# A change to a kernel

A Trainium2 kernel in Tile. Each change is traced through the code before it is run; then its result is given, and at the end why.

## The inputs

From the reference program:

~~~python
D_MODEL = 1024
BATCH = 1
SEQ = 256
DEPTH = 1
DEC_BATCH = 1
DEC_SEQ = 2048
PAST_LEN = 128
GLA_HEADS = 4
GLA_WIDTH = D_MODEL // 2
GLA_DV = GLA_WIDTH // GLA_HEADS
GLA_DK = GLA_DV // 2
GLA_KWIDTH = GLA_HEADS * GLA_DK
GLA_GATE_RANK = 16
GLA_GATE_TAU = 16.0
GLA_CHUNK = 64
SGU_HEADS = 4
SGU_WIDTH = D_MODEL // 4
SGU_HEAD_DIM = SGU_WIDTH // SGU_HEADS
SGU_CHUNK = 128
POOL_WINDOWS = (2, 4, 8, 16)
POOL_GROUPS = len(POOL_WINDOWS)
POOL_WIDTH = D_MODEL // 4
POOL_GROUP_DIM = POOL_WIDTH // POOL_GROUPS
MIX_WIDTH = GLA_WIDTH + SGU_WIDTH + POOL_WIDTH
D_FF = ((8 * D_MODEL // 3 + 127) // 128) * 128
EPS = 1e-6
IN_PARTS = (GLA_KWIDTH, GLA_KWIDTH, GLA_WIDTH, GLA_WIDTH, 2 * GLA_GATE_RANK,
            SGU_WIDTH, SGU_WIDTH, POOL_WIDTH)
IN_WIDTH = sum(IN_PARTS)
IN_SPLITS = tuple(int(s) for s in np.cumsum(IN_PARTS)[:-1])
kernel_name = "hybrid_gla_sgu_pool_encoder"
_first_inputs = setup_inputs
_narrow_inputs = setup_inputs
~~~

The reference program's inputs, by name, type and shape:

~~~text
x_prompt: float32 [1, 256, 1024]
x_sample: float32 [1, 2048, 1024]
norm1_g: float32 [1, 1024]
w_in: float32 [1, 1024, 2336]
gla_gate_w2: float32 [1, 2, 16, 256]
gla_gate_b: float32 [1, 2, 256]
gla_norm_g: float32 [1, 512]
sgu_ln_g: float32 [1, 256]
sgu_ln_b: float32 [1, 256]
sgu_w: float32 [1, 4, 128, 128]
sgu_b: float32 [1, 4, 128]
pool_w: float32 [1, 4, 64, 64]
pool_scale: float32 [1, 256]
w_o: float32 [1, 1024, 1024]
norm2_g: float32 [1, 1024]
w_ffn_in: float32 [1, 1024, 5632]
conv_w: float32 [1, 3, 2816]
conv_b: float32 [1, 2816]
w_ffn_out: float32 [1, 2816, 1024]
norm_f: float32 [1024]
~~~

## The kernel

This version passes the check below. Parts that the changes do not touch are left out, as marked.

~~~python
import heapq
from contextlib import ExitStack
import numpy as np
import concourse.bass as bass
import concourse.tile as tile
from concourse import mybir
from concourse._compat import with_exitstack
F32 = mybir.dt.float32
F32R = mybir.dt.float32r
U8 = mybir.dt.uint8
AF = mybir.ActivationFunctionType
ALU = mybir.AluOpType
PSUM = bass.MemoryType.PSUM
DRAM = bass.MemoryType.DRAM
P = 128
D = 1024
KD = D // P
S_SAMPLE = 2048
S_PROMPT = 256
T = S_SAMPLE + S_PROMPT
NT = T // P
DFF = 2816
NJ = DFF // P
EPS = 1e-6
W1C = 1312
W2C = 1024
NRAW = 4
NAO = 4
NR = 8
ND = 6
NT1 = 6
NRG = 2
NX = 4
AB = dict(acc=2, sq=1, hh=2, rb=1)
HG = 6
PG = 1
HW1 = 656
NVX = 2
TX = (4, 0, 3, 1)
PA = 8
S2 = (8, 2, 1)
FG = (6, 3, 4, 8, 2, 1)
FF = (4, 2, 4, 3, 2, 0)
GD0 = (2, 2, 2, 5, 2, 2)
GF0 = (0, 1, 1, 2, 1, 1)
GD1 = (2, 2, 2, 2, 2, 2)
GF1 = (1, 1, 1, 2, 1, 4)
HP = (5, 3, 3, 3)
XG = 30
BORDER = ((0, 2, 13), (1, 2, 16), (2, 2, 19), (3, 2, 22), (0, 0, 42), (0, 1, 45), (1, 0, 48), (1, 1, 52),
          (2, 0, 56), (2, 1, 60), (3, 0, 64), (3, 1, 68), (0, 3, 78), (1, 3, 82), (2, 3, 86), (3, 3, 90))
BM = (12, 9, 1, 6, 3)
MAN = ("DVE", "Activation", "Pool", "SP")
G1 = (0, 512, 896, 1312)
PARTS = (3, 3, 3, 3, 3, 3, 4)
NU = max(PARTS)
NUT = 8
CW = 388
C_ID = 0
C_TF = 128
C_TB = 256
C_MF = 384
C_MB = 512
C_IW = 640
C_EL = 642
C_ER = 658
C_N = 674
V_G1 = 0
V_SO = 8
V_G2 = 16
V_NF = 24
V_SB = 32
V_CW = 36
V_CB = V_CW + 3 * NJ
V_N = V_CB + NJ
CH = 384
BLOCKS = [
    [[(0, S_SAMPLE, t + CH, CH)], [(0, S_SAMPLE, t, CH)]] for t in (S_SAMPLE - 2 * CH, S_SAMPLE - 4 * CH)
] + [
    [[(0, S_SAMPLE, 128, CH)], [(0, S_SAMPLE, 0, 128), (S_SAMPLE, S_PROMPT, 0, S_PROMPT)]],
]
SUPERS = (((13, 3),), ((9, 4),), ((6, 3),), ((2, 4),), ((0, 2), (16, 2)))
EARLY = 2
NAMES = ("A11", "S1", "S2", "S3", "S4", "A12", "A22")
class Pipe:
    def __init__(self):
        self.pos, self.n, self.heap = 0, 0, []
    def add(self, gen, delay=0):
        self.n += 1
        heapq.heappush(self.heap, (self.pos + delay, self.n, gen))
    def step(self):
        at, n, gen = heapq.heappop(self.heap)
        try:
            d = next(gen)
        except StopIteration:
            return
        heapq.heappush(self.heap, (max(at, self.pos) + d, n, gen))
    def tick(self):
        self.pos += 1
        while self.heap and self.heap[0][0] <= self.pos:
            self.step()
    def flush(self):
        while self.heap:
            self.step()
@with_exitstack
def trunk(ctx: ExitStack, tc: tile.TileContext, xT, wa, wb, gw2, gb, rows, wsT, plw, wo, w1, w2, vec, cst, yT):
    nc = tc.nc
    V, SC, GP, TE, SY = nc.vector, nc.scalar, nc.gpsimd, nc.tensor, nc.sync
    const = ctx.enter_context(tc.tile_pool(name="const", bufs=1))
    psp = ctx.enter_context(tc.tile_pool(name="psp", bufs=1, space=PSUM))
    dr = ctx.enter_context(tc.tile_pool(name="dr", bufs=1, space=DRAM))
    ctx.enter_context(tc.manual_schedule(engines={mybir.EngineType.PE}))
    def ps(name):
        return psp.tile([P, 512], F32, tag="ps", name=name, bufs=5)
    def pmt(name):
        return psp.tile([P, 512], F32, tag="pm", name=name, bufs=3)
    def rawt(name):
        return rawp.tile([P, 1024], F32, tag="raw", name=name)
    d_q = [dr.tile([P, 512], F32, name=f"dq{i}") for i in range(NT)]
    d_o = [dr.tile([P, 512], F32, name=f"do{i}") for i in range(NT)]
    d_e = [dr.tile([P, 512], F32, name=f"de{i}") for i in range(NT)]
    d_c = [dr.tile([P, 2, 2, P], F32, name=f"dc{i}") for i in range(NT)]
    d_w = [dr.tile([P, KD, P], F32, name=f"dw{c}") for c in range(KD)]
    tiles_of = [[i for s, n in runs for i in range(s, s + n)] for runs in SUPERS]
    d_x = [dr.tile([P, KD, len(ts) * P], F32, name=f"dx{u}") for u, ts in enumerate(tiles_of)]
    d_h = [dr.tile([P, KD, len(ts) * P], F32, name=f"dh{u}") for u, ts in enumerate(tiles_of[:EARLY])]
    d_b = {(b, kk): dr.tile([P, 7, CW], F32, name=f"db{b}_{kk}") for b in range(1, len(BLOCKS)) for kk in range(4)}
    vc = const.tile([P, V_N], F32, name="vc")
    ident = const.tile([P, P], F32, name="ident")
    ones = const.tile([P, P], F32, name="ones")
    V.memset(ones, 1.0)
    mhalf = const.tile([P, 8], F32, name="mhalf")
    V.memset(mhalf, -0.5)
    rr = const.tile([P, NT], F32, name="rr")
    rh = const.tile([P, NT], F32, name="rh")
    cc = const.tile([P, NT, 4], F32, name="cc")
    r2 = const.tile([P, NT], F32, name="r2")
    def split(hi, lo, src, scale=None, eng=None):
        if scale is None:
            SC.activation(hi, src, AF.Copy)
            (eng or V).tensor_tensor(out=lo, in0=src, in1=hi.bitcast(F32), op=ALU.subtract)
        else:
            SC.activation(hi, src, AF.Copy, scale=scale)
            V.scalar_tensor_tensor(out=lo, in0=src, scalar=scale, in1=hi.bitcast(F32),
                                   op0=ALU.mult, op1=ALU.subtract)
    def mm3(out, lh, ll, rhs_h, rhs_l, first, last):
        TE.matmul(out, lh, rhs_h, start=first, stop=False)
        TE.matmul(out, lh, rhs_l, start=False, stop=False)
        TE.matmul(out, ll, rhs_h, start=False, stop=last)
    h4 = lambda t_: t_.rearrange("p (h d) -> p h d", h=4)
    v4 = lambda t_: t_.rearrange("p (h e d) -> p h e d", h=4, e=2)
    pipe, hpipe, opipe, hjobs = Pipe(), Pipe(), Pipe(), []
    SC.preload_act_table_set("natural_log_exp_and_others")
    pre = {}
    def pool(name, bufs, side=None):
        return tc.alloc_tile_pool(name=name, bufs=bufs, side=side, reuse_waits="tile")
    rawp = pool("rawp", NRAW)
    swp = pool("swp", 1)
    cs = swp.tile([P, C_N], F32, name="cs")
    tri = swp.tile([P, 2, P], F32R, name="tri")
    msk = swp.tile([P, 2, P], U8, name="msk")
    xpool = pool("xpool", 2)
    vx = pool("vx", 1)
    vk = [vx.tile([P, 2, W2C], F32R, name=f"vk{k}") for k in range(NVX)]
    def wbload(k):
        pre[k] = rawt("rawb")
        SY.dma_start(out=pre[k], in_=wb[k])
    def w2prep(k):
        split(vk[k][:, 0], vk[k][:, 1], pre[k], vc[:, V_G1 + k:V_G1 + k + 1])
        if k + NRAW < KD:
            wbload(k + NRAW)
    def w2early(k):
        w2prep(k)
        return
        yield
    if True:
        w1p = pool("s1w", 1)
        wp = w1p
        s1p = pool("s1", 2, "right")
        sp = s1p
        wh = [wp.tile([P, 2, W1C], F32R, name=f"wk{k}") for k in range(KD)]
        XW = 16 + P
        PAD = 8
        xs, post = {}, {}
        def load1(i):
            xt = xpool.tile([P, KD, P], F32, tag="xt", name="xt")
            SY.dma_start(out=xt, in_=xT[i])
            xs[i] = [xt]
        def prep1(i):
            xt = xs[i][0]
            xh = xpool.tile([P, KD, P], F32R, tag="xh", name="xh")
            xl = xpool.tile([P, KD, P], F32R, tag="xl", name="xl")
            if i:
                split(xh, xl, xt)
            else:
                for k in range(0, KD, 4):
                    split(xh[:, k:k + 4], xl[:, k:k + 4], xt[:, k:k + 4])
                    if not k:
                        yield
            sq = sp.tile([P, KD, P], F32, tag="sq", name="sq", bufs=1)
            SC.activation(sq, xt, AF.Square)
            GP.tensor_tensor(out=sq[:, 0:4], in0=sq[:, 0:4], in1=sq[:, 4:8], op=ALU.add)
            GP.tensor_tensor(out=sq[:, 0:2], in0=sq[:, 0:2], in1=sq[:, 2:4], op=ALU.add)
            GP.tensor_tensor(out=sq[:, 0], in0=sq[:, 0], in1=sq[:, 1], op=ALU.add)
            xs[i] = (xh, xl, sq)
        xt = xpool.tile([P, KD, P], F32, tag="xt", name="xt")
        xs[0] = [xt]
        SY.dma_start(out=xt[:, 0:4], in_=xT[0][:, 0:4])
        SY.dma_start(out=vc, in_=vec)
        first = prep1(0)
        next(first)
        for k in range(KD):
            for c0, c1 in ((0, HW1), (HW1, W1C)):
                raw = rawt("rawa")
                SY.dma_start(out=raw[:, 0:c1 - c0], in_=wa[k][:, c0:c1])
                split(wh[k][:, 0, c0:c1], wh[k][:, 1, c0:c1], raw[:, 0:c1 - c0], vc[:, V_G1 + k:V_G1 + k + 1])
            if k == 0:
                SY.dma_start(out=xt[:, 4:8], in_=xT[0][:, 4:8])
                load1(1)
                next(first, None)
            if k == 1:
                next(prep1(1), None)
        SY.dma_start(out=cs, in_=cst)
        SY.dma_start(out=ident, in_=cst[:, C_ID:C_ID + P])
        V.tensor_copy(tri[:, 0, :], cs[:, C_TF:C_TF + P])
        V.tensor_copy(tri[:, 1, :], cs[:, C_TB:C_TB + P])
        V.tensor_copy(msk[:, 0, :], cs[:, C_MF:C_MF + P])
        V.tensor_copy(msk[:, 1, :], cs[:, C_MB:C_MB + P])
        zr = rawt("zr")[0:98]
        for r in range(3):
            SY.dma_start(out=zr[32 * r:32 * r + 32, 0:512], in_=gw2)
        SY.dma_start(out=zr[96:98, 0:512], in_=gb)
        zw = sp.tile([98, 512], F32R, name="zw", bufs=1)
        SC.activation(zw, zr[:, 0:512], AF.Copy)
        V.tensor_tensor(out=zw[32:64], in0=zr[32:64, 0:512], in1=zw[32:64].bitcast(F32), op=ALU.subtract)
        zl = sp.tile([98, 512], F32R, tag="qd", name="zl", bufs=1)
        V.tensor_tensor(out=zl[96:98], in0=zr[96:98, 0:512], in1=zw[96:98].bitcast(F32), op=ALU.subtract)
        SY.dma_start(out=zw[97:98].bitcast(F32), in_=zl[97:98].bitcast(F32))
        pw = sp.tile([P, 2, P], F32, name="pw", bufs=1)
        SY.dma_start(out=pw, in_=plw)
        NZ = 1
        af = [sp.tile([P, 512], F32, name=f"af{i}", bufs=1) for i in range(NZ)]
        ab = [sp.tile([P, 512], F32, name=f"ab{i}", bufs=1) for i in range(NZ)]
        for t_ in af + ab:
            GP.memset(t_, 0.0)
        lrs = [sp.tile([98, P], F32R, name=f"lrs{i}", bufs=1) for i in range(NZ)]
        for t_ in lrs:
            GP.memset(t_[96:98].bitcast(F32), 1.0)
        def stat1(i):
            pss = ps("pss")
            TE.matmul(pss[:, 0:1], xs[i][2][:, 0], ones[:, 0:1], start=True, stop=True)
            ms = sp.tile([P, 1], F32, tag="ms", name="ms")
            V.tensor_scalar(out=ms, in0=pss[:, 0:1], scalar1=1.0 / D, scalar2=EPS, op0=ALU.mult, op1=ALU.add)
            GP.tensor_tensor(out=rr[:, i:i + 1], in0=ms, in1=mhalf[:, 0:1], op=ALU.pow)
            GP.tensor_scalar(out=rh[:, i:i + 1], in0=rr[:, i:i + 1], scalar1=0.5, scalar2=None, op0=ALU.mult)
        def evac1(i, p1, pm, g):
            c0, c1 = G1[g], G1[g + 1]
            SC.activation(p1[:, c0:c1], pm[g][:, 0:c1 - c0], AF.Copy, scale=rr[:, i:i + 1])
        def main1(tiles):
            p1 = {i: sp.tile([P, W1C], F32, tag="p1", name="p1", bufs=3) for i in tiles}
            pm = {i: [(ps if n else pmt)(f"pm{g}") for g in range(3)] for n, i in enumerate(tiles)}
            def mm(i, k, g):
                xh, xl, _ = xs[i]
                c0, c1 = G1[g], G1[g + 1]
                mm3(pm[i][g][:, 0:c1 - c0], xh[:, k], xl[:, k], wh[k][:, 0, c0:c1], wh[k][:, 1, c0:c1], k == 0, k == KD - 1)
                pipe.tick()
            if tiles[0] in (0, NT - 1):
                for k in range(KD):
                    for i in tiles:
                        for g in ((0, 1, 2) if i == 0 else (2, 0, 1)):
                            mm(i, k, g)
                    if k in (2, 5) and k // 3 < len(tiles):
                        stat1(tiles[k // 3])
                def end():
                    for n, i in enumerate(tiles):
                        for g in (2, 0, 1):
                            evac1(i, p1[i], pm[i], g)
                        pipe.add(post1(i, p1[i]), 2 + 8 * n)
                if tiles[0] == 0:
                    end()
                return end
            else:
                i, = tiles
                for g in (2, 0, 1):
                    for k in range(KD):
                        mm(i, k, g)
                        if g == 2 and k == 2:
                            stat1(i)
                    evac1(i, p1[i], pm[i], g)
                    if g == 2:
                        pipe.add(post1(i, p1[i]), 10 if i == 2 else 3)
        state = {}
        def post1(i, p1):
            first_of = i in (0, 16)
            last_of = i in (15, 17)
            qv = p1[:, 0:256].rearrange("p (h e d) -> p h e d", h=4, e=1)
            kv = p1[:, 256:512].rearrange("p (h e d) -> p h e d", h=4, e=1)
            vv = p1[:, 512:1024].rearrange("p (h d) -> p h d", h=4)
            lr3 = sp.tile([P, 3, 32], F32, tag="lr3", name="lr3", bufs=1)
            V.tensor_copy(lr3, p1[:, 1024:1056].rearrange("p (e r) -> p e r", e=1).to_broadcast([P, 3, 32]))
            pt = ps("plr")
            TE.transpose(pt[0:96, 0:P], lr3.rearrange("p e r -> p (e r)"), ident)
            for b in range(2):
                TE.transpose(pt[:, (b + 1) * P:(b + 2) * P], p1[:, 1056 + b * P:1056 + (b + 1) * P], ident)
            ls = lrs[i % NZ]
            SC.activation(ls[0:96], pt[0:96, 0:P], AF.Copy)
            V.tensor_tensor(out=ls[64:96], in0=pt[64:96, 0:P], in1=ls[64:96].bitcast(F32), op=ALU.subtract)
            xp = sp.tile([P, 2, 2 * PAD + P], F32, tag="xp", name="xp", bufs=3)
            SC.activation(xp[:, :, PAD:PAD + P], pt[:, P:3 * P].rearrange("p (b t) -> p b t", b=2), AF.Copy)
            if last_of:
                pipe.add(pools(i, xp), PA)
            yield 4
            pz = ps("pz")
            TE.matmul(pz, ls, zw, start=True, stop=True)
            e1 = sp.tile([P, 512], F32, tag="e1", name="e1", bufs=1)
            SC.activation(e1, pz, AF.Abs)
            SC.activation(e1, e1, AF.Exp, scale=-1.0)
            SC.activation(e1, e1, AF.Ln, bias=1.0)
            la = sp.tile([P, 512], F32, tag="la", name="la", bufs=1)
            V.scalar_tensor_tensor(out=la, in0=pz, scalar=0.0, in1=e1, op0=ALU.min, op1=ALU.subtract)
            lah = sp.tile([P, 512], F32R, tag="lah", name="lah", bufs=1)
            lal = sp.tile([P, 512], F32R, tag="lal", name="lal", bufs=1)
            split(lah, lal, la)
            yield 9
            pg = ps("pg")
            pgv = v4(pg)
            for e in range(2):
                for n, lx in enumerate((lah, lal)):
                    TE.matmul(pgv[:, :, e], tri[:, e], v4(lx)[:, :, e], start=(n == 0), stop=(n == 1),
                              skip_group_check=True)
            pd = ps("pd")
            for h in range(4):
                TE.transpose(pd[:, h * P:(h + 1) * P], la[:, h * P:(h + 1) * P], ident)
            qd = sp.tile([P, 512], F32, tag="qd", name="qd", bufs=1)
            kd = sp.tile([P, 512], F32, tag="kd", name="kd", bufs=1)
            SC.activation(qd, pg, AF.Exp)
            SC.activation(kd, pg, AF.Exp, scale=-1.0)
            ee = sp.tile([P, 4, 2], F32, tag="ee", name="ee")
            V.tensor_reduce(out=ee.rearrange("p h c -> p (h c)"), in_=pd.rearrange("p (a t) -> p a t", t=64),
                            axis=mybir.AxisListType.X, op=ALU.add)
            SC.activation(ee, ee, AF.Exp, scale=1.0 / 16.0)
            for e in range(2):
                V.scalar_tensor_tensor(out=v4(qd)[:, :, e], in0=qv[:, :, 0], scalar=0.125, in1=v4(qd)[:, :, e],
                                       op0=ALU.mult, op1=ALU.mult)
            V.tensor_tensor(out=v4(kd), in0=kv.to_broadcast([P, 4, 2, 64]), in1=v4(kd), op=ALU.mult)
            if not first_of:
                V.tensor_tensor(out=cc[:, i - 1], in0=state["ee"][:, :, 1], in1=ee[:, :, 0], op=ALU.mult)
            state["ee"] = ee
            yield 6
            ptq, ptk = ps("ptq"), ps("ptk")
            for h in range(4):
                TE.transpose(ptq[:, h * P:(h + 1) * P], qd[:, h * P:(h + 1) * P], ident)
            for h in range(4):
                TE.transpose(ptk[:, h * P:(h + 1) * P], kd[:, h * P:(h + 1) * P], ident)
            qT = sp.tile([P, 512], F32, tag="qT", name="qT")
            kT = sp.tile([P, 512], F32, tag="kT", name="kT", bufs=1)
            SC.activation(qT, ptq, AF.Copy)
            V.tensor_copy(kT, ptk)
            GP.dma_start(out=d_q[i], in_=qT)
            pu = ps("pu")
            for h in range(4):
                TE.matmul(pu[:, h * P:(h + 1) * P], kd[:, h * P:(h + 1) * P], vv[:, h], start=True, stop=True)
            nx = None
            if not last_of:
                nx = sp.tile([P, 512], F32, tag="sx", name="sx")
            if first_of:
                SC.activation(nx[0:64], pu[0:64], AF.Copy)
            else:
                sx = state["sx"]
                SC.activation(sx[64:128], pu[64:128], AF.Copy)
                V.tensor_tensor(out=h4(sx), in0=h4(sx), in1=cc[:, i - 1].rearrange("p (h e) -> p h e", e=1).to_broadcast([P, 4, P]),
                                op=ALU.mult)
                GP.dma_start(out=d_e[i - 1], in_=sx)
                if nx is not None:
                    V.tensor_tensor(out=nx[0:64], in0=pu[0:64], in1=sx[0:64], op=ALU.add)
            state["sx"] = nx
            yield 4
            a0, a1 = af[i % NZ], ab[i % NZ]
            pa = [ps(f"pa{e}") for e in range(2)]
            for h in range(4):
                for e in range(2):
                    TE.matmul(pa[e][:, h * P:(h + 1) * P], kT[64 * e:64 * e + 64, h * P:(h + 1) * P],
                              qT[64 * e:64 * e + 64, h * P:(h + 1) * P], start=True, stop=True)
            for e, at in ((0, a0), (1, a1)):
                V.copy_predicated(h4(at), msk[:, e:e + 1].to_broadcast([P, 4, P]), h4(pa[e]))
            at = sp.tile([P, 512], F32, tag="at", name="at", bufs=1)
            V.tensor_tensor(out=at, in0=a0, in1=a1, op=ALU.add)
            yield 6
            po = ps("po")
            for h in range(4):
                TE.matmul(po[:, h * P:(h + 1) * P], at[:, h * P:(h + 1) * P], vv[:, h], start=True, stop=True)
            os_ = sp.tile([P, 512], F32, tag="os", name="os", bufs=1)
            SC.activation(os_, po, AF.Copy)
            GP.dma_start(out=d_o[i], in_=os_)
            if not last_of:
                yield from pools(i, xp)
        def pools(i, xp):
            if i in (0, 16):
                GP.memset(xp[:, :, 0:PAD], 0.0)
            else:
                pv_ = state["xp"]
                GP.tensor_copy(xp[:, :, 0:PAD], pv_[:, :, P:P + PAD])
                GP.tensor_copy(pv_[:, :, PAD + P:2 * PAD + P], xp[:, :, PAD:2 * PAD])
                yield from pool_tile(i - 1, pv_, i - 1 in (0, 16), False)
            state["xp"] = xp
            if i in (15, 17):
                GP.memset(xp[:, :, PAD + P:2 * PAD + P], 0.0)
                yield from pool_tile(i, xp, False, True)
        def pool_tile(i, xp, first, last):
            W = 2 * PAD + P
            s2 = sp.tile([P, 2, W], F32, tag="s2", name="s2", bufs=1)
            s4 = sp.tile([P, 2, W], F32, tag="s4", name="s4", bufs=1)
            s8 = sp.tile([P, W], F32, tag="s8", name="s8", bufs=1)
            s16 = sp.tile([P, W], F32, tag="s16", name="s16", bufs=1)
            V.tensor_tensor(out=s2[:, :, 1:W], in0=xp[:, :, 0:W - 1], in1=xp[:, :, 1:W], op=ALU.add)
            V.tensor_tensor(out=s4[:, :, 2:W - 1], in0=s2[:, :, 1:W - 2], in1=s2[:, :, 3:W], op=ALU.add)
            V.tensor_tensor(out=s8[:, 4:W - 3], in0=s4[:, 1, 2:W - 5], in1=s4[:, 1, 6:W - 1], op=ALU.add)
            yield PG
            V.tensor_tensor(out=s16[:, PAD:PAD + P], in0=s8[:, 4:4 + P], in1=s8[:, 12:12 + P], op=ALU.add)
            dd = sp.tile([P, 2, P], F32, tag="dd", name="dd", bufs=1)
            for (r0, b, sw) in ((0, 0, s2[:, 0]), (64, 0, s4[:, 0]), (0, 1, s8), (64, 1, s16)):
                r = slice(r0, r0 + 64)
                if first:
                    V.tensor_tensor(out=sw[r, PAD:PAD + 8], in0=sw[r, PAD:PAD + 8],
                                    in1=cs[r, C_EL + 8 * b:C_EL + 8 * b + 8], op=ALU.mult)
                if last:
                    V.tensor_tensor(out=sw[r, PAD + P - 8:PAD + P], in0=sw[r, PAD + P - 8:PAD + P],
                                    in1=cs[r, C_ER + 8 * b:C_ER + 8 * b + 8], op=ALU.mult)
                V.scalar_tensor_tensor(out=dd[r, b], in0=sw[r, PAD:PAD + P], scalar=cs[r, C_IW + b:C_IW + b + 1],
                                       in1=xp[r, b, PAD:PAD + P], op0=ALU.mult, op1=ALU.subtract)
                if r0:
                    yield PG
            co = sp.tile([P, 2, 2, P], F32R, tag="co", name="co", bufs=1)
            split(co[:, 0], co[:, 1], dd)
            GP.dma_start(out=d_c[i], in_=co.bitcast(F32))
        def wo_prep(c):
            raw = rawt("rawo")
            rv = raw.rearrange("p (k n) -> p k n", k=KD)
            SY.dma_start(out=rv, in_=wo[c])
            yield 8
            V.tensor_tensor(out=rv, in0=rv, in1=vc[:, V_SO:V_SO + KD].rearrange("p (k e) -> p k e", e=1).to_broadcast([P, KD, P]),
                            op=ALU.mult)
            yield 8
            pf = ps("pf")
            for b in range(2):
                TE.matmul(pf[:, b * P:(b + 1) * P], pw[:, b], rv[:, 6 + b], start=True, stop=True)
            SC.activation(raw[:, 6 * P:8 * P], pf[:, 0:2 * P], AF.Copy)
            GP.dma_start(out=d_w[c], in_=rv)
        for i in range(NT):
            if i + 2 < NT:
                load1(i + 2)
            if 1 <= i < NT - 1:
                next(prep1(i + 1), None)
            if 2 <= i < 2 + KD:
                pipe.add(wo_prep(i - 2), 1)
            if i >= 12 and len(pre) < NRAW:
                wbload(len(pre))
            if NT - 1 - NVX <= i < NT - 1:
                pipe.add(w2early(i - NT + 1 + NVX), 12)
            if i == 0:
                main1([0, 1])
            elif i > 1:
                end1 = main1([i])
        w1p.release()
    if True:
        w2p = pool("s2w", 1)
        wp = w2p
        s2p = pool("s2", 2)
        sp2 = s2p
        vk += [wp.tile([P, 2, W2C], F32R, name=f"vk{k}") for k in range(NVX, KD)]
        wh = vk
        ws = wp.tile([P, 4, P], F32, name="ws")
        rw = wp.tile([P, 512], F32, name="rw")
        xs, ld = {}, {}
        ready = pipe.pos + 34
        def hold(d):
            return max(d, ready - pipe.pos)
        def load2(i):
            xt = xpool.tile([P, KD, P], F32, tag="xt", name="xt2")
            SY.dma_start(out=xt, in_=xT[i])
            first_of, last_of = i in (0, 16), i in (15, 17)
            sl = sp2.tile([P, 512], F32, tag="sl", name="sl", bufs=3)
            if last_of:
                GP.memset(sl[64:128], 0.0)
            else:
                SY.dma_start(out=sl[64:128], in_=d_e[i][64:128])
            if first_of:
                GP.memset(sl[0:64], 0.0)
            else:
                SY.dma_start(out=sl[0:64], in_=d_e[i - 1][0:64])
            qT = sp2.tile([P, 512], F32, tag="qT", name="qT2")
            SY.dma_start(out=qT, in_=d_q[i])
            oi = sp2.tile([P, 512], F32, tag="oi", name="oi")
            SY.dma_start(out=oi, in_=d_o[i])
            xh = xpool.tile([P, KD, P], F32R, tag="xh", name="xh2")
            xl = xpool.tile([P, KD, P], F32R, tag="xl", name="xl2")
            xs[i] = (xh, xl)
            ld[i] = (sl, qT, oi)
            yield S2[0]
            SC.activation(xh, xt, AF.Copy)
            yield S2[1]
            V.tensor_tensor(out=xl, in0=xt, in1=xh.bitcast(F32), op=ALU.subtract)
            yield S2[2]
            if not last_of:
                pv_ = ld[i + 1][0]
                for h in range(4):
                    V.scalar_tensor_tensor(out=sl[64:128, h * P:(h + 1) * P], in0=pv_[64:128, h * P:(h + 1) * P],
                                           scalar=cc[64:128, i, h:h + 1], in1=sl[64:128, h * P:(h + 1) * P],
                                           op0=ALU.mult, op1=ALU.add)
        def gla2(i, box):
            sl, qT, oi = ld[i]
            po = ps("po2")
            for h in range(4):
                TE.matmul(po[:, h * P:(h + 1) * P], qT[:, h * P:(h + 1) * P], sl[:, h * P:(h + 1) * P], start=True, stop=True)
            yield 1
            V.tensor_tensor(out=oi, in0=po, in1=oi, op=ALU.add)
            yield 1
            sq = sp2.tile([P, 512], F32, tag="sq", name="sq2", bufs=1)
            SC.activation(sq, oi, AF.Square)
            yield 1
            so = sp2.tile([P, 4], F32, tag="so", name="so")
            V.tensor_reduce(out=so, in_=h4(sq), axis=mybir.AxisListType.X, op=ALU.add)
            V.tensor_scalar(out=so, in0=so, scalar1=1.0 / P, scalar2=EPS, op0=ALU.mult, op1=ALU.add)
            yield 1
            GP.tensor_tensor(out=so, in0=so, in1=mhalf[:, 0:4], op=ALU.pow)
            yield 2
            V.tensor_scalar(out=so, in0=so, scalar1=rh[:, i:i + 1], scalar2=None, op0=ALU.mult)
            box["so"] = so
        group = []
        def sgu2(i, pm, get, t0, more):
            uv = sp2.tile([P, 512], F32, tag="uv", name="uv")
            SC.activation(uv, pm, AF.Gelu_apprx_tanh, scale=rr[:, i:i + 1])
            yield 1
            bs = sp2.tile([P, 8], F32, tag="bs", name="bs")
            V.bn_stats(out=bs[:, 0:6], in_=uv[:, 256:512])
            mv = sp2.tile([P, 2], F32, tag="mv", name="mv")
            V.bn_aggr(out=mv, in_=bs[:, 0:6])
            V.tensor_scalar(out=mv[:, 1:2], in0=mv[:, 1:2], scalar1=EPS, scalar2=None, op0=ALU.add)
            yield 1
            GP.tensor_tensor(out=mv[:, 1:2], in0=mv[:, 1:2], in1=mhalf[:, 0:1], op=ALU.pow)
            yield 2
            vn = group[0][2] if group else sp2.tile([P, 2, 256], F32, tag="vn", name="vn", bufs=1)
            v1 = vn[:, len(group)]
            group.append((uv, t0, vn))
            V.tensor_scalar(out=v1, in0=uv[:, 256:512], scalar1=mv[:, 0:1], scalar2=mv[:, 1:2],
                            op0=ALU.subtract, op1=ALU.mult)
            V.tensor_tensor(out=v1, in0=v1, in1=rw[:, 0:256], op=ALU.mult)
            V.tensor_tensor(out=v1, in0=v1, in1=rw[:, 256:512], op=ALU.add)
            if more:
                return
            yield 4
            ready = list(group)
            group.clear()
            m = len(ready)
            pb = ps("pb")
            for h in range(4):
                TE.matmul(pb[:, h * P:h * P + 64 * m], ws[:, h], vn[:, 0:m, h * 64:(h + 1) * 64], start=True, stop=True)
            yield 1
            for n, (uv, _, _) in enumerate(ready):
                for h in range(4):
                    V.scalar_tensor_tensor(out=uv[:, h * 64:(h + 1) * 64], in0=pb[:, h * P + n * 64:h * P + n * 64 + 64],
                                           scalar=vc[:, V_SB + h:V_SB + h + 1], in1=uv[:, h * 64:(h + 1) * 64],
                                           op0=ALU.add, op1=ALU.mult)
            yield hold(3)
            mh, ml = get()
            pt = ps("ptu")
            for n, (uv, _, _) in enumerate(ready):
                for b in range(2):
                    o = (2 * n + b) * P
                    TE.transpose(pt[:, o:o + P], uv[:, b * P:(b + 1) * P], ident)
            yield 1
            for n, (_, t0, _) in enumerate(ready):
                hi, src = mh[:, 4:6, t0:t0 + P], pt[:, 256 * n:256 * n + 256].rearrange("p (b t) -> p b t", t=P)
                SC.activation(hi, src, AF.Copy)
            yield 1
            for n, (_, t0, _) in enumerate(ready):
                hi, src = mh[:, 4:6, t0:t0 + P], pt[:, 256 * n:256 * n + 256].rearrange("p (b t) -> p b t", t=P)
                V.tensor_tensor(out=ml[:, 4:6, t0:t0 + P], in0=src, in1=hi.bitcast(F32), op=ALU.subtract)
        def gate2(i, pm, box, get, t0):
            oi = ld[i][2]
            th = sp2.tile([P, 512], F32, tag="th", name="th")
            SC.activation(th, pm, AF.Tanh, scale=rh[:, i:i + 1])
            yield 1
            V.scalar_tensor_tensor(out=th, in0=th, scalar=1.0, in1=pm, op0=ALU.add, op1=ALU.mult)
            yield 1
            so = box["so"]
            for h in range(4):
                V.scalar_tensor_tensor(out=th[:, h * P:(h + 1) * P], in0=oi[:, h * P:(h + 1) * P],
                                       scalar=so[:, h:h + 1], in1=th[:, h * P:(h + 1) * P], op0=ALU.mult, op1=ALU.mult)
            yield hold(4)
            mh, ml = get()
            pt = ps("ptg")
            for b in range(4):
                TE.transpose(pt[:, b * P:(b + 1) * P], th[:, b * P:(b + 1) * P], ident)
            yield 1
            hi, src = mh[:, 0:4, t0:t0 + P], pt.rearrange("p (b t) -> p b t", t=P)
            SC.activation(hi, src, AF.Copy)
            yield 1
            V.tensor_tensor(out=ml[:, 0:4, t0:t0 + P], in0=src, in1=hi.bitcast(F32), op=ALU.subtract)
        def pool2(i, get, t0):
            mh, ml = get()
            SY.dma_start(out=mh[:, 6:8, t0:t0 + P].bitcast(F32), in_=d_c[i][:, 0])
            SY.dma_start(out=ml[:, 6:8, t0:t0 + P].bitcast(F32), in_=d_c[i][:, 1])
            return
            yield
        def main2(i, n, get, t0, more):
            xh, xl = xs[i]
            box = {}
            pipe.add(gla2(i, box), 2)
            pm = [pmt(f"qm{g}") for g in range(2)]
            def mm(k, g):
                mm3(pm[g], xh[:, k], xl[:, k], wh[k][:, 0, g * 512:(g + 1) * 512], wh[k][:, 1, g * 512:(g + 1) * 512],
                    k == 0, k == KD - 1)
                hpipe.tick()
                pipe.tick()
            if n == 0:
                for k in range(KD):
                    for g in (1, 0):
                        if g and k + NVX + 3 < KD:
                            w2prep(k + NVX + 3)
                        mm(k, g)
                pipe.add(sgu2(i, pm[1], get, t0, more))
            else:
                for k in range(KD):
                    mm(k, 1)
                pipe.add(sgu2(i, pm[1], get, t0, more))
                for k in range(KD):
                    mm(k, 0)
            pipe.add(gate2(i, pm[0], box, get, t0))
            if n + 1 < len(seq):
                pipe.add(pool2(i, get, t0), hold(6))
        def wo_load(u, c, a):
            if u == len(SUPERS) - 1:
                rv = box2["acc"].tile([P, 4, P], F32, tag="wr", name="wr", bufs=4)
            else:
                if a == 0:
                    wx["raw", c] = rawt("rawo").rearrange("p (k n) -> p k n", k=KD)
                rv = wx["raw", c][:, 4 * a:4 * a + 4]
            wx["raw", c, a] = rv
            SY.dma_start(out=rv, in_=d_w[c][:, 4 * a:4 * a + 4])
        def wo_split(c, a):
            if a == 0:
                wx["h"] = box2["o"].tile([P, KD, P], F32R, tag="oh", name="oh")
                wx["l"] = box2["o"].tile([P, KD, P], F32R, tag="ol", name="ol")
            split(wx["h"][:, 4 * a:4 * a + 4], wx["l"][:, 4 * a:4 * a + 4], wx.pop(("raw", c, a)))
        def xr_load(u, c):
            xr = box2["o"].tile([P, 4, P], F32, tag="xr", name="xr")
            o = 0
            for s, m in SUPERS[u]:
                SY.dma_start(out=xr[:, o:o + m], in_=xT[s:s + m, :, c].rearrange("i p t -> p i t"))
                o += m
            return xr
        def stat2(u, acc, alloc):
            pn = ps("pn2")
            for q in range(len(tiles_of[u])):
# ... lines 656 to 697 left out
        def store(dst, src):
            SY.dma_start(out=dst, in_=src)
            return
            yield
        wx = {}
        def look(u):
            return 2 if u == len(SUPERS) - 1 else 3
        def ahead2(u):
            for c in range(look(u)):
                for a in range(2):
                    wo_load(u, c, a)
            wx[0] = xr_load(u, 0)
            yield 8
            for a in range(2):
                wo_split(0, a)
                wo_load(u, look(u), a)
                yield 2
        def out2(u, get, between=None, begun=None):
# ... lines 716 to 718 left out
            alloc = atmp if between else lambda name: box2["acc"].tile([P, 256], F32, tag=name, name=name, bufs=AB[name])
            acc = [alloc("acc") for _ in range(0, n, width)]
            def sums(c, xf):
                for a, o in zip(acc, range(0, n, width)):
                    w = min(width, n - o)
                    sq = alloc("sq") if c else a
                    SC.activation(sq[:, 0:w], xf[:, o:o + w], AF.Square)
                    yield 1
                    if c:
                        V.tensor_tensor(out=a[:, 0:w], in0=a[:, 0:w], in1=sq[:, 0:w], op=ALU.add)
# ... lines 729 to 754 left out
        def order_of(runs):
            return [t for s, m in runs for t in reversed(range(s, s + m))]
        def getter(s):
            def get():
                if "o" not in box2:
                    s1p.release()
                    box2["acc"] = pool("accp", 2, "right")
                    box2["o"] = pool("s2o", 2, "right")
                if s not in box2:
                    box2[s] = tuple(box2["o"].tile([P, KD, 512], F32R, tag=f"m{a}", name=f"m{a}", bufs=1) for a in "hl")
                return box2[s]
            return get
# ... lines 767 to 809 left out
    if True:
# ... lines 811 to 814 left out
        def tmp(name):
            return fu.tile([P, CW], F32, tag="t", name=name, bufs=NT1)
        def xtmp(name):
            return ft.tile([P, 2, CW], F32, tag="x", name=name, bufs=NX)
        def atmp(name):
            if name in ("acc", "rb"):
                return ft.tile([P, CW], F32, tag="ac", name=name, bufs=2)
            return ft.tile([P, CW], F32, tag="sq", name=name, bufs=2)
        def begin(gen):
            pipe.add(gen, next(gen))
        def cols_of(segs):
            col, out = 0, []
            for (base, S, s0, n) in segs:
                out.append((col, base, S, s0 - 1, s0 + n + 1))
                col += n + 2
            return col, out
# ... lines 831 to 844 left out
        def zero(ap):
            GP.memset(ap, 0.0)
        def width_of(blk):
            return max(cols_of(segs)[0] for segs in blk)
        def load_pair(blk, q, kk, src):
            w, segs = width_of(blk), blk[q]
            t = xtmp("xs")
            n = cols_of(segs)[0]
            if n < w:
                zero(t[:, :, n:w])
            load_cols(t, segs, slice(kk, kk + 5, 4), src)
            return t[:, :, 0:w]
        BP = dict(B11=(0, 0), B21=(0, 1), T3=(1, 0), B22=(1, 1), T1=(2, 0), T2=(2, 1), T4=(3, 0))
        def btiles():
            return [fb.tile([P, 2, 2 if p < 3 else 1, 4, CW], F32R, tag=f"B{p}", name=f"B{p}") for p in range(4)]
        def hprep(blk, box):
            w = box["w"] = width_of(blk)
            B = box["B"] = btiles()
# ... lines 863 to 866 left out
            def put(n, kk, src, eng=None):
                p, e = BP[n]
                split(B[p][:, 0, e, kk, 0:w], B[p][:, 1, e, kk, 0:w], src, eng=eng)
# ... lines 870 to 935 left out
        def bload(bi, box):
            w = box["w"] = width_of(BLOCKS[bi])
            B = box["B"] = btiles()
            got = {}
            def load(kk, p):
                m = 2 if p < 3 else 1
                got[kk, p] = xtmp("b")[:, 0:m, 0:w]
                SY.dma_start(out=got[kk, p], in_=d_b[bi, kk][:, 2 * p:2 * p + m, 0:w])
# ... lines 944 to 961 left out
        SUMS = ("S1", "S2", "S3", "S4")
        d_s = [[dr.tile([P, 4, P], F32, name=f"ds{j}_{n}") for n in SUMS] for j in range(NJ)]
        def rawt4(name):
            return fr.tile([P, 4, P], F32, tag="r", name=name, bufs=NR)
        def rawop(j, n):
            t = rawt4(n)
            SY.dma_start(out=t, in_=w1[j][:, int(n[1]) - 1, 4 * int(n[2]) - 4:4 * int(n[2])] if n[0] == "A"
                         else d_s[j][SUMS.index(n)])
            return t
        def keep(j, n, t):
            SY.dma_start(out=d_s[j][SUMS.index(n)], in_=t)
        def comb(out, a, b, o):
            GP.tensor_tensor(out=out, in0=a, in1=b, op=o)
            return out
        def operand(i, n, src):
            t = fa.tile([P, 2, 4, P], F32R, tag="ao", name=n, bufs=NAO)
            fw[i][n] = t
            split(t[:, 0], t[:, 1], src, eng=GP if n[0] == "S" else V)
# ... lines 980 to 985 left out
            def ahead(n):
                for _ in range(n):
                    if len(raws) < len(later):
                        i, name = later[len(raws)]
                        raws.append(rawop(i % NJ, name))
# ... lines 991 to 1032 left out
        def astep(n=1):
            for _ in range(n):
                next(ops, None)
        def lead(n, d):
            for _ in range(n):
                astep()
                yield d
        def ffn1(i, j, box, us):
# ... lines 1041 to 1043 left out
            def prod(bank, a, b, start):
                for kk in range(4):
                    st = start and kk == 0
                    o, ah, al, bh, bl = bank[:, 0:w], A[a][:, 0, kk], A[a][:, 1, kk], B[BP[b][0]][:, 0, BP[b][1], kk, 0:w], B[BP[b][0]][:, 1, BP[b][1], kk, 0:w]
                    TE.matmul(o, ah, bh, start=st, stop=False, skip_group_check=True)
                    TE.matmul(o, ah, bl, start=False, stop=False, skip_group_check=True)
                    TE.matmul(o, al, bh, start=False, stop=kk == 3, skip_group_check=True)
                    if kk == 0:
                        astep()
                    pipe.tick()
                    hpipe.tick()
            def add(out, a, b):
                V.tensor_tensor(out=out, in0=a, in1=b, op=ALU.add)
            cw = lambda e: vc[:, V_CW + e * NJ + j:V_CW + e * NJ + j + 1]
            out = us[j] = {}
            def gate(q, a, up, d):
# ... lines 1060 to 1070 left out
                uh = fu.tile([P, CW - 2], F32R, tag="uh", name="uh", bufs=NUT)
                ul = fu.tile([P, CW - 2], F32R, tag="ul", name="ul", bufs=NUT)
# ... lines 1073 to 1096 left out
        def loadw2(job):
            j0, n, c, t = job
            gr[job] = fu.tile([P, NU, P], F32, tag="rg", name="rg", bufs=NRG)[:, 0:n]
            SY.dma_start(out=gr[job], in_=w2[c][:, j0:j0 + n])
        def prepw2(job):
            rv, n = gr.pop(job), job[1]
            gh = fu.tile([P, NU, P], F32R, tag="gh", name="gh", bufs=2)
            gl = fu.tile([P, NU, P], F32R, tag="gl", name="gl", bufs=2)
            gw[job] = gh, gl
            SC.activation(gh[:, 0:n], rv, AF.Copy)
            yield 2
            V.tensor_tensor(out=gl[:, 0:n], in0=rv, in1=gh[:, 0:n].bitcast(F32), op=ALU.subtract)
        def before(jobs):
            yield 1
            loadw2(jobs[0])
            loadw2(jobs[1])
            yield 12
            begin(prepw2(jobs[0]))
            yield 5
            begin(prepw2(jobs[1]))
            yield 2
            loadw2(jobs[2])
            loadw2(jobs[3])
        def sqadd(acc, src, no, g=None):
            if acc[1]:
                s = atmp("sq")[:, 0:no]
                SC.activation(s, src, AF.Square)
                yield 2
                (GP if g is None else V).tensor_tensor(out=acc[0], in0=acc[0], in1=s, op=ALU.add)
            else:
                SC.activation(acc[0], src, AF.Square)
                acc[1] = True
            if g is not None:
                SC.activation(src, src, AF.Copy, scale=g)
# ... lines 1131 to 1161 left out
        def load2f(segs, q, w):
            x2 = fu.tile([P, KD, CW], F32, tag=f"x2{q}", name="x2")
            n = cols_of(segs)[0]
            if n < w:
                zero(x2[:, :, n:w])
            load_cols(x2, segs, slice(0, KD), d_x)
            return x2
        def finish(blk, q, xs, no, acc, gaps, nxt=None):
            x2 = xs[q]
            yield gaps[0]
            starts = starts_of(no)
            pn = ps("pn")
            nb = len(starts)
            for b, c0 in enumerate(starts):
                TE.matmul(pn[:, b:b + 1], acc[:, c0:c0 + P], ones[:, 0:1], start=True, stop=True)
            yield gaps[1]
            r = ft.tile([P, 4], F32, tag="rt", name="rt", bufs=2)
            V.tensor_scalar(out=r[:, 0:nb], in0=pn[:, 0:nb], scalar1=1.0 / D, scalar2=EPS, op0=ALU.mult, op1=ALU.add)
            GP.tensor_tensor(out=r[:, 0:nb], in0=r[:, 0:nb], in1=mhalf[:, 0:nb], op=ALU.pow)
            yield gaps[2]
            dg = acc
            for b, c0 in enumerate(starts):
                n = min(P, no - b * P)
                SC.activation(dg[:, b * P:b * P + n], ident[:, P - n:P], AF.Copy, scale=r[:, b:b + 1])
            yield gaps[3]
            pr = ps("pr")
            TE.matmul(pr[:, 0:no], ones, dg[:, 0:no], start=True, stop=True)
            SC.activation(acc, pr[:, 0:no], AF.Copy)
            pr = acc
            for k in range(KD):
                yield gaps[4]
                V.scalar_tensor_tensor(out=x2[:, k, 1:1 + no], in0=x2[:, k, 1:1 + no], scalar=vc[:, V_NF + k:V_NF + k + 1],
                                       in1=pr[:, 0:no], op0=ALU.mult, op1=ALU.mult)
                if k % 4 == 3:
                    yield gaps[5]
                    for (col, base, S, lo, hi) in cols_of(blk[q])[1]:
                        SY.dma_start(out=yT[:, k - 3:k + 1, base + lo + 1:base + hi - 1], in_=x2[:, k - 3:k + 1, col + 1:col + hi - lo - 1])
# ... lines 1199 to 1201 left out
        def starts_of(no):
            return list(range(0, no - P + 1, P)) + [no - P] * (no % P > 0)
        def last_norm(blk, q, xs, no, acc):
# ... lines 1205 to 1213 left out
            r = ft.tile([P, 4], F32, tag="rt", name="rt", bufs=2)
# ... lines 1215 to 1243 left out
        def first_x(w):
            for q, segs in enumerate(BLOCKS[0]):
                xs[q] = load2f(segs, q, w)
                yield XG
# ... lines 1248 to 1285 left out
                    def nxt(q=q, nx=nx, segs=BLOCKS[bi + 1][q], w=nbox["w"]):
                        nx[q] = load2f(segs, q, w)
# ... lines 1288 to 1313 left out
def kernel(**inputs):
# ... lines 1315 to 1318 left out
    x = np.concatenate([g["x_sample"].reshape(S_SAMPLE, D), g["x_prompt"].reshape(S_PROMPT, D)], 0)
    xT = np.ascontiguousarray(x.reshape(NT, P, KD, P).transpose(0, 3, 2, 1))
    w = g["w_in"][0]
    wa = np.ascontiguousarray(np.concatenate([w[:, 0:1024], w[:, 1536:1568], w[:, 2080:2336]], 1).reshape(KD, P, W1C))
# ... lines 1323 to 1348 left out
    args = [nc.dram_tensor(f"in_{n}", a.shape, mybir.dt.from_np(a.dtype), kind="ExternalInput").ap() for n, a in arrays.items()]
    y = nc.dram_tensor("out_y", (P, KD, T), F32, kind="ExternalOutput").ap()
# ... lines 1351 to 1358 left out
~~~

## The check

Each version is built for the chip and then run in the instruction-level simulator with its race detector on. The run must end, and the outputs must be finite and agree with the reference within bounds. A version can fail by a data race, a semaphore race, a deadlock, NaN or inf, wrong values, a read of memory that it has not written, or a refusal by the build. The simulator fills memory that was never written with NaN and refuses most reads of bytes that still belong to an earlier tile. Tile gives a tile its slot at its first write; tiles of one tag take their slots in the order in which the code first writes them, while other ready work may be reordered; a deadlock over slots is found when the kernel is built.

## Change 1, to the kernel above

~~~diff
--- before.py
+++ after.py
@@ -36,6 +36,7 @@
 PG = 1
 HW1 = 656
 NVX = 2
+GAPS = ((4, 9, 6, 4, 6), (8, 13, 10, 7, 9))
 TX = (4, 0, 3, 1)
 PA = 8
 S2 = (8, 2, 1)
@@ -293,6 +294,7 @@
         def post1(i, p1):
             first_of = i in (0, 16)
             last_of = i in (15, 17)
+            gaps = GAPS[i == NT - 1]
             qv = p1[:, 0:256].rearrange("p (h e d) -> p h e d", h=4, e=1)
             kv = p1[:, 256:512].rearrange("p (h e d) -> p h e d", h=4, e=1)
             vv = p1[:, 512:1024].rearrange("p (h d) -> p h d", h=4)
@@ -309,7 +311,7 @@
             SC.activation(xp[:, :, PAD:PAD + P], pt[:, P:3 * P].rearrange("p (b t) -> p b t", b=2), AF.Copy)
             if last_of:
                 pipe.add(pools(i, xp), PA)
-            yield 4
+            yield gaps[0]
             pz = ps("pz")
             TE.matmul(pz, ls, zw, start=True, stop=True)
             e1 = sp.tile([P, 512], F32, tag="e1", name="e1", bufs=1)
@@ -321,7 +323,7 @@
             lah = sp.tile([P, 512], F32R, tag="lah", name="lah", bufs=1)
             lal = sp.tile([P, 512], F32R, tag="lal", name="lal", bufs=1)
             split(lah, lal, la)
-            yield 9
+            yield gaps[1]
             pg = ps("pg")
             pgv = v4(pg)
             for e in range(2):
@@ -346,7 +348,7 @@
             if not first_of:
                 V.tensor_tensor(out=cc[:, i - 1], in0=state["ee"][:, :, 1], in1=ee[:, :, 0], op=ALU.mult)
             state["ee"] = ee
-            yield 6
+            yield gaps[2]
             ptq, ptk = ps("ptq"), ps("ptk")
             for h in range(4):
                 TE.transpose(ptq[:, h * P:(h + 1) * P], qd[:, h * P:(h + 1) * P], ident)
@@ -374,7 +376,7 @@
                 if nx is not None:
                     V.tensor_tensor(out=nx[0:64], in0=pu[0:64], in1=sx[0:64], op=ALU.add)
             state["sx"] = nx
-            yield 4
+            yield gaps[3]
             a0, a1 = af[i % NZ], ab[i % NZ]
             pa = [ps(f"pa{e}") for e in range(2)]
             for h in range(4):
@@ -385,7 +387,7 @@
                 V.copy_predicated(h4(at), msk[:, e:e + 1].to_broadcast([P, 4, P]), h4(pa[e]))
             at = sp.tile([P, 512], F32, tag="at", name="at", bufs=1)
             V.tensor_tensor(out=at, in0=a0, in1=a1, op=ALU.add)
-            yield 6
+            yield gaps[4]
             po = ps("po")
             for h in range(4):
                 TE.matmul(po[:, h * P:(h + 1) * P], at[:, h * P:(h + 1) * P], vv[:, h], start=True, stop=True)
@@ -472,7 +474,7 @@
         ws = wp.tile([P, 4, P], F32, name="ws")
         rw = wp.tile([P, 512], F32, name="rw")
         xs, ld = {}, {}
-        ready = pipe.pos + 34
+        ready = pipe.pos + 50
         def hold(d):
             return max(d, ready - pipe.pos)
         def load2(i):
~~~

### Trace

1. The hunks in order.
 - `GAPS` is a new constant: two rows of five delays.
 - `gaps = GAPS[i == NT - 1]` in `post1`: row 1 for i = 17, else row 0.
 - Five `yield` values in `post1` become `gaps[0]` to `gaps[4]`. They place the work of tiles `pz`, `e1`, `pg`, `qd`, `ptq`, `pu`, `pa`, `at`, `po`.
 - `ready = pipe.pos + 50`, before 34. It feeds `hold`, used in `sgu2`, `gate2` and `main2`, and so decides when `get()` releases `s1p` and when the held transposes are traced.
 - No shape, index, bank or tag changes.

2. `GAPS`. `i == NT - 1` is a Python bool and indexes a tuple as 0 or 1. Row 0 is (4, 9, 6, 4, 6), the values replaced. Tiles 0 to 16 keep their trace order.

3. `post1(17)`. Could it overtake or fall behind `post1(16)`, which leaves `state["sx"]` and `state["ee"]`? `main1([16])` adds its `post1` after its first 8 products with delay 3. 16 products of tile 16 and 24 of tile 17 follow, 40 ticks, and the sum of row 0 is 29. Tile 16 is finished before tile 17 starts, so a slower tile 17 changes nothing there.

4. Does `pools(17, xp)` keep its input? It is added at the first step with `PA` = 8 and has six yields of 1, so it is done about 16 ticks after `post1(17)` begins. It does not read anything from the delayed stages.

5. Is `s1p` released before `post1(17)` ends? `getter` calls `s1p.release()` at the first `get()`. `end()` adds `post1(17)` with delay 2, and row 1 sums to 8+13+10+7+9 = 47, so the `po` step lies at 49 after the call of `end1`. The first held `get()` lies at 50. Before, the figures were 31 and 34. Where `end1` is called is in lines left out. If it is called at the phase's start, 49 precedes 50, and the release is in order by one tick. The printed lines do not settle more than that.

6. Of the outputs of tile 17, `d_q[17]`, `d_o[17]` and `d_e[16]` are read by `load2(17)` and `load2(16)`, which belong to the last entry of `SUPERS`. The first super is `((13, 3),)`, so its reads are far from these writes.

7. Next, `ready`. `order_of` gives 15, 14, 13 for the first super. Count ticks from `ready`'s line, one per `mm` in `main2`. Products of tile 15 take ticks 1–16, of tile 14 ticks 17–32, of tile 13 ticks 33–48. A generator added with delay 0 at position p first runs at tick p+1.

8. `sgu2` for each tile.
 - Tile 15 is added after its 16 products and runs at 17: `uv(15)` is written.
 - Tile 14 is added after 8 of its products, at 24, and runs at 25: `uv(14)` is written.
 - Tile 13 is added at 40, and runs at 41: `uv(13)` is written.
 `uv` has no `bufs`, and `s2p = pool("s2", 2)`, so there are two slots. `uv(13)` is the third tile of the tag and needs the slot of `uv(15)` or `uv(14)`.

9. When are those slots given up? Their last readers are `TE.transpose(pt[:, o:o + P], uv[...])`, after `yield hold(3)`. The value of `more` is set in left-out lines, but `vn` is `[P, 2, 256]`, so a group has at most two tiles, and `t0` and `get` belong to one super. The groupings are therefore (15, 14)(13), (15)(14, 13) or singles.
 - Grouping (15, 14): `sgu2(14)` steps at 25, 26, 27, 29, 33 (`pb`), 34 (the multiply-adds), then `hold(3)` = max(3, 50 − 34) = 16, so tick 50.
 - Grouping (15): steps at 17, 18, 19, 21, 25, 26, then hold gives 24, again tick 50.
 In each case no transpose of `uv(15)` or `uv(14)` is traced before tick 50. With 34, the first case came out at max(3, 0) = 3, tick 37, before `uv(13)` at 41.

10. Is a late release harmful by itself? The write of `uv(13)` then waits for its slot. What matters is whether PE meets something that needs `uv(13)` before those transposes. The kernel opens `tc.manual_schedule(engines={mybir.EngineType.PE})`, so PE keeps the traced order.

11. `sgu2(13)`: `uv(13)` at 41, `bn_stats` at 42, the power at 43, `vn` at 45. Tile 13 is the last of its super, so in each grouping `more` is false and the code yields 4: tick 49. There stands `TE.matmul(pb[:, h * P:h * P + 64 * m], ws[:, h], vn[:, 0:m, ...])`. It reads `vn`, computed from `uv(13)[:, 256:512]`.

12. So PE's order is: tick 49, the `pb` matmuls of tile 13; tick 50, the transposes of `uv(15)` and `uv(14)`. The chain: the `pb` matmul waits for `vn(13)`; `vn(13)` waits for the activation that writes `uv(13)`; that activation waits for a `uv` slot; the slot waits for the transposes; the transposes stand behind the `pb` matmul on PE. This closes a cycle, which no reordering on ACT, DVE or Pool opens.

13. Could the tick count be off by enough to open it? The `pb` step precedes the held step by one tick. The heap sorts by position, so even if the pipe were flushed or ticked by other code, key 49 is popped before key 50. If `main2` of tile 13 were preceded by extra ticks, the order could turn; the seq loop is left out, but `main2` prints exactly one `pipe.tick()` per product, and ticks between tiles are not seen. This is the remaining doubt.

14. `th` for comparison: `gate2` writes `th(15)` at 17, `th(14)` at 33, `th(13)` at 49, with two slots. The release of `th(15)` is by `ptg` transposes at tick 50. The first PE reader of `th(13)` is its own `ptg`, after 50, so this inversion does not itself close a cycle.

15. `pm` has three slots. `qm1(13)` is read by the blocked activation and stays held; `qm0(14)`'s slot is freed by `gate2(14)`, so tile 12's first product has a `pm` slot. This adds no earlier stop.

16. Weighing: the longer delays of `post1(17)` look consistent with `ready` by one tick, with the call of `end1` unseen. The `uv` cycle stands on printed lines apart from the grouping and the absence of extra ticks, and would be found while the kernel is built. The forecast is a deadlock over the two `uv` slots.

Verdict before the run: it deadlocks (chance of passing: 12 in 100).

### Result

The version deadlocked.

~~~text
DeadlockException: Deadlock detected!
Tile uv_4372 (needed by I-4373, InstActivation from kernel.py::534) is waiting for a slot of tag 'uv' (without tag= or offset=, a tile's tag is its name) of pool 's2' (bufs=2); all of that tag's slots are held by uv_4136, uv_4224.
Tile oi_4425 (needed by I-4426, InstDMACopy from kernel.py::496) is waiting for a slot of tag 'oi' (without tag= or offset=, a tile's tag is its name) of pool 's2' (bufs=2); all of that tag's slots are held by oi_4147, oi_4276.
If the tiles on a line above must be live at the same time, raise bufs= for their tag or give some of them another tag.
  line 1353, in kernel: with tile.TileContext(nc) as tc:
~~~

## Trying a fix

Steps 9 to 12 found this fault. uv_4372 at kernel.py::534 is likely uv(13), and holders uv_4136 and uv_4224 tiles 15 and 14; bufs=2 is theirs. oi_4425 is likely a follower. The held transposes must precede tick 49, so both ready and row 1 must shrink.

~~~diff
--- before.py
+++ after.py
@@ -37,5 +37,5 @@
 HW1 = 656
 NVX = 2
-GAPS = ((4, 9, 6, 4, 6), (8, 13, 10, 7, 9))
+GAPS = ((4, 9, 6, 4, 6), (7, 12, 9, 6, 8))
 TX = (4, 0, 3, 1)
 PA = 8
@@ -475,5 +475,5 @@
         rw = wp.tile([P, 512], F32, name="rw")
         xs, ld = {}, {}
-        ready = pipe.pos + 50
+        ready = pipe.pos + 47
         def hold(d):
             return max(d, ready - pipe.pos)
~~~

The held transposes move to tick 47, before `pb` of tile 13 at 49 and before the `qm0` products of tile 12, which also need `uv(13)` read out. Row 1 sums to 42, so `po` comes at 44 after `end1`, keeping the original three-tick lead over the release of `s1p`; every delay stays above row 0. No space is added. The unseen call of `end1` and shifted PSUM use remain risks, and a pass is likely. Chance of passing: 86 in 100.

The patched version passed the check.

The run confirms that the two edits together end the deadlock. By the tick count the earlier `ready` does it, but neither edit was run alone, and the patched version was not run on a chip. The patch cures the fault for the check and gives up three ticks of hold and five of row 1's 47.

On "must precede tick 49": on a tie the heap pops the generator added first, so by the tick count +49 would also order the transposes before `pb` of tile 13, but not before the first product of tile 12. For the deadlock only `ready` "must shrink"; row 1 bears on the release of `s1p`. Tile 12's `qm0` products need the `pm` slot of `qm1(13)` or `qm0(13)`, not "`uv(13)` read out".

## Why change 1 failed

A slot is given up only after its tile's last reader, and PE under `tc.manual_schedule` keeps the traced order. So the last reader of one of the first two tiles must be traced on PE before any PE instruction that depends on the third. The rule comes from the code, the check's slot rule and the message. Before the change, +34 put the first `uv` transposes at tick 37 if tiles 15 and 14 form a group, or at 34 if tile 15 stands alone, well ahead of 49 in both cases.

On a chip. The build stops while the instructions are being ordered, so no program exists and nothing reaches a chip.

The trace in hindsight. Steps 8 to 12 decided it, and the tick counts hold when recounted.

Step 4 is false in "done about 16 ticks after": `PA` = 8 plus six yields of 1 is 14.

The message bears out the order that step 13 doubted. Steps 5, 9 and 13 rested partly on left-out lines: where `end1` is called, the value of `more`, the loop over `seq`. The message does not show which grouping holds, and the cycle follows in each. The patched version has a margin of three ticks in place of the one of step 5, on the same assumption about `end1`. The trace did not foresee the `oi` line.

To carry over. When a change delays the last reader of a tile on an engine that keeps code order, count the ticks at which the tag's next tiles are first written and at which that engine first needs their results. The last reader of at least one of the tiles that hold the tag's slots must come before the engine's first instruction that depends on the next tile; with two slots, that is the third.
